# A change to a kernel

A Trainium2 kernel in raw Bass. Each change is traced through the code before it is run; then its result is given, and at the end why.

## The inputs

From the reference program:

~~~python
D_MODEL = 1024
BATCH = 1
SEQ = 256
DEPTH = 1
CHUNK = 64
MEM_LEN = 256
CONV_DIM = D_MODEL
CONV_WIDTH = 3
SB_HEADS = 16
SB_HEAD_DIM = 64
SB_DIM = SB_HEADS * SB_HEAD_DIM
SB_BLOCK = 128
X_HEADS = 4
X_HEAD_DIM = 256
X_DIM = X_HEADS * X_HEAD_DIM
N_BRANCH = 3
D_FF = 4 * D_MODEL
EPS = 1e-6
IN_SPLITS = [CONV_DIM, CONV_DIM, CONV_DIM, SB_DIM, SB_DIM, SB_DIM, X_DIM, N_BRANCH * D_MODEL]
IN_COLS = int(sum(IN_SPLITS))
DEPTH_2 = 2
FOX_HEADS = 8
FOX_HEAD_DIM = 64
FOX_WIDTH = FOX_HEADS * FOX_HEAD_DIM
RET_HEADS = 4
RET_HEAD_DIM = 128
RET_WIDTH = RET_HEADS * RET_HEAD_DIM
MIX_WIDTH = FOX_WIDTH + RET_WIDTH
IN_COLS_2 = 3 * FOX_WIDTH + FOX_HEADS + 4 * RET_WIDTH
D_FF_2 = 4 * D_MODEL
Q_BLOCK = 128
RET_CHUNK = 128
ROPE_BASE = 10000.0
LN_EPS = 1e-5
GN_EPS = 1e-5
DEEPNORM_ALPHA = (2 * DEPTH_2) ** 0.25
DEEPNORM_BETA = (8 * DEPTH_2) ** -0.25
_drawn_inputs = setup_inputs
def setup_inputs(seed=0):
    out = dict(first_inputs(seed))
    for name, value in second_inputs(seed + 1).items():
        if name != "x":
            out[name + "_2"] = value
    return out
def setup_inputs(seed=0):
    import zlib
    import numpy as np
    out = dict(_drawn_inputs(seed))
    spreads = {}
    factors = {'g_mix': 2.689,
     'g_mem': 8.0,
     'q_norm_g': 8.0,
     'k_norm_g': 8.0,
     'g_mlp': 3.034,
     'ret_gn_g_2': 8.0}
    for name, (base, spread) in spreads.items():
        noise = np.random.default_rng([zlib.crc32(name.encode()), seed]).standard_normal(out[name].shape)
        drawn = base * np.exp(spread * noise) if base else spread * noise
        out[name] = __import__('jax').numpy.asarray(drawn.astype(out[name].dtype))
    for name, factor in factors.items():
        out[name] = (out[name] * factor).astype(out[name].dtype)
    return out
~~~

## The kernel

This version passes the check below. Parts that the changes do not touch are left out, as marked.

~~~python
import numpy as np
import concourse.bass as bass
from concourse import mybir
from contextlib import ExitStack
F32 = mybir.dt.float32
F32R = mybir.dt.float32r
ALU = mybir.AluOpType
ACT = mybir.ActivationFunctionType
AX = mybir.AxisListType
P = 128
D = 1024
T = 256
# ... lines 13 to 15 left out
LAYERS = 2
EPS_RMS, EPS_LN, EPS_GN = 1e-6, 1e-5, 1e-5
ALPHA = (2 * LAYERS) ** 0.25
# ... lines 19 to 27 left out
HALVES2 = 50
# ... lines 29 to 34 left out
N_MLP, N_END, N_LN = 0, 1, 2
C_ID, C_PAST, C_KEEP, C_ONE, CONSTS1 = 0, 128, 256, 384, 640
C_COS, C_SIN, C_DECAY, C_CAUSAL, CONSTS2 = 0, 128, 384, 1408, 1792
class Steps:
# ... lines 39 to 43 left out
    def settle(self):
        self.eng.wait_ge(self.sem, self.base + self.n)
def build(nc, mem_t, x_t, x, w1, w2, rows1, rows2, rows3, par1, par2, con1, con2, turns, out):
    with ExitStack() as ctx:
        def sb(name, shape, dt=F32):
            return ctx.enter_context(nc.sbuf_tensor(name, shape, dt))
        def sem(name):
            return ctx.enter_context(nc.semaphore(name))
# ... lines 52 to 88 left out
        X = B2[:, :, :].rearrange("p a t -> p (a t)").rearrange("p (m n) -> p m n", m=2)
# ... lines 90 to 92 left out
        ln_rows = [B[:, :, :].rearrange("p a t -> p (a t)").rearrange("p (r n) -> p r n", r=2)
                   for B in (B3, B1)]
        stats = rs[:, 0, 0:64].rearrange("p (m n) -> p m n", m=2)
# ... lines 96 to 114 left out
        decay = con[:, C_DECAY:C_DECAY + 4 * T].rearrange("p (h n) -> p h n", h=4)
        causal = con[:, C_CAUSAL:C_CAUSAL + 384]
        gate_rows = soft[0:FOX_HEADS, 0, 0:T]
        gate_tmp = soft[0:FOX_HEADS, 1, 0:T]
        decays = rs[:, :, :].rearrange("p a t -> p (a t)")[0:FOX_HEADS, 256:512]
        bias = B6[:, :, :].rearrange("p h (t k) -> p h t k", t=2)
        sb_pt = B7[:, 0:3, :].rearrange("p a t -> p (a t)").rearrange("p (h n) -> p h n", h=2)
        fl = spb[:, 0, :, :]
        fpt = spb[:, 1, :, :]
        gps = ctx.enter_context(nc.psum_tensor("gps", [P, 4, 512], F32))
        aps = ctx.enter_context(nc.psum_tensor("aps", [P, 4, 512], F32))
        raw_loaded = [sem("raw_loaded0"), sem("raw_loaded1")]
        x_piece = [sem(f"x_piece{i}") for i in range(4)]
        w_piece = [sem(f"w_piece{i}") for i in range(8)]
# ... lines 129 to 135 stand in the diff
            hd_sq hd_var hd_log hd_r hd_z hd_tr hd_out up_low
            cx_s cx_max cx_exp cx_p cx_t cx_pt cx_o cx_oe ox_hi ox_lo
            mg mg_tr mg_hi mg_lo ffn_relu ffn_sq ffn_hi hidden
            wf_hi_ready wf_lo_ready f_mm f_top f_gate
            f_sp f_decay f_out f_in0 f_in1 fx_s fx_l fx_max fx_e fx_p fx_t fx_pt fx_o fx_ohi fx_oe
            rt_x rt_tr rt_c rg_sig rg_t rn_s rn_m rn_o gn_v gn_log gn_r gn_n gn_y gn_tr gn_hi gn_lo""".split()
        s = {n: sem(n) for n in names}
        block = ctx.enter_context(nc.Block())
        heads_ends = (MK + 1, MK + 3, XQ + 1, XQ + 3)
        heads = sqh
        hd_sum, hd_v, hd_tmp, hd_r0 = (small[:, i, 8:12] for i in range(4))
        hd_a, hd_r = small[:, 2, 12:16], small[:, 3, 12:16]
        def heads_bank(n, j):
            return aps[:, j if n < 3 else 2 + j, :]
        def acc(m, cp):
            return aps[:, 2 * m + cp, :]
        def wo_acc(m, cp):
            return gps[:, ((1, 2), (3, 0))[m][cp], :]
        def chunk(buf, m, j):
            return buf[:, m, 512 * j:512 * (j + 1)]
# ... lines 156 to 163 left out
        def ahead(n):
            return n % 2 == 0 or n == 2 * LAYERS - 1
        def aheads(n):
            return 2 * sum(ahead(i) for i in range(n))
        def residuals(n):
            return 4 * (N_LN + n) - aheads(n)
# ... lines 170 to 195 left out
        @block.sync
        def _(sp):
# ... lines 198 to 202 left out
            for k in range(KT):
                c = slice(k % 4 * 512, k % 4 * 512 + 512)
                sp.dma_start(raw[:, raw_slot(k // 4), c], w1[k // 4][:, c]).then_inc(w_piece[k], 16)
            sp.dma_start(cst[:, :], con1).then_inc(s["cst_loaded"], 16)
            for k in range(4):
                c = slice(k * 512, k * 512 + 512)
# ... lines 209 to 214 left out
            for k in range(4):
                c = slice(k * 512, k * 512 + 512)
# ... lines 217 to 233 left out
            sp.dma_start(X, x.rearrange("(m p) d -> p m d", p=P)).then_inc(s["x_loaded"], 16)
            def load_main(first, last):
                with sp.Fori(first, last) as i:
# ... lines 237 to 246 left out
            for ly in range(LAYERS):
                h0 = ly * HALVES2 + HALVES1
                def load_pair(i):
                    for a in range(2):
                        load(h0, 2 * i + a, w2[ly * HALVES2 + 2 * i + a])
                def load_rows(i):
                    sp.dma_start(ln_rows[i].rearrange("p r n -> p (r n)"),
# ... lines 254 to 269 left out
                load(h0, LFFN, w2[ly * HALVES2 + LFFN])
                sp.wait_ge(s["rn_o"], 2 * ly + 2)
                load_rows(0)
                load(h0, LFFN + 1, w2[ly * HALVES2 + LFFN + 1])
                sp.wait_ge(s["gn_lo"], 2 * ly + 2)
                load_rows(1)
                if ly + 1 < LAYERS:
                    sp.dma_start(lpar[:, :], par2[ly + 1]).then_inc(s["lpar_loaded"], 16)
                load_pair(10)
                load_pair(11)
                with sp.Fori(12, HALVES2 // 2) as i:
                    for a in range(2):
                        sp.wait_ge(s["lo_ready"], i * 2 + (h0 + a - 1))
                        sp.dma_start(raw[:, a, :], w2[i * 2 + (ly * HALVES2 + a)])\
                          .then_inc(raw_loaded[a], 16)
                if ly + 1 < LAYERS:
                    for a in range(2):
                        load(h0 + HALVES2, LFV + a, w2[(ly + 1) * HALVES2 + a])
            for m in range(2):
                for j in range(2):
                    sp.wait_ge(s["t_z"], 4 * (N_LN + 2 * LAYERS - 2) + 2 * m + j + 1)
                    sp.dma_start(out[m * P:(m + 1) * P, 512 * j:512 * (j + 1)], chunk(X, m, j))\
                      .then_inc(s["out_stored"], 16)
            sp.wait_ge(s["out_stored"], 64)
        @block.scalar
        def _(act):
            st = Steps(act, s["act_step"])
            def split(h0, l, start=False):
                act.wait_ge(raw_loaded[raw_slot(l)], raw_count(h0, l))
                if not start:
                    act.wait_ge(s["gemm_done"], h0 + (l - 3))
                act.activation(w_hi[:, ring(l), :], raw[:, raw_slot(l), :], ACT.Copy)\
                   .then_inc(s["hi_ready"], 1)
            def split_gates(n):
                act.wait_ge(s["lpar_loaded"], 16 * (n + 1))
                act.activation(wf_hi, lpar[:, W_F:PARAMS2], ACT.Copy).then_inc(s["wf_hi_ready"], 1)
            def bank(l, ringsize=3):
# ... lines 307 to 309 left out
            def evac(dst, src, done, scale=1.0):
                act.wait_ge(s["gemm_done"], done)
                act.activation(dst, src, ACT.Copy, scale=scale).then_inc(s["evac"], 1)
            def rsqrt_start(v, tmp, r0, done):
                st.mark(act.activation(tmp, v, ACT.Ln))
                st.settle()
                act.activation(r0, tmp, ACT.Exp, scale=-0.5).then_inc(done, 1)
# ... lines 317 to 322 left out
            def rms_hi(i, q, nbuf, hi):
                act.wait_ge(s["nt"], i * 4 + (q + 1))
                act.activation(hi[:, 2 * q:2 * q + 2, :], nbuf[:, 2 * q:2 * q + 2, 0:T], ACT.Copy)\
                   .then_inc(s["nhi"], 1)
            def turn_hi(n, i, hi):
                m, j = i // 2, i % 2
                act.wait_ge(s["t_tr"], 4 * n + i + 1)
                act.activation(operand(hi, m, j), four(turned(m, j)), ACT.Copy)\
                   .then_inc(s["nhi"], 1)
            def root_start(i, m):
                act.wait_ge(s["t_var"], 2 * i + m + 1)
                st.mark(act.activation(stats[:, m, 18:19], stats[:, m, 14:15], ACT.Ln))
                st.settle()
                act.activation(stats[:, m, 15:16], stats[:, m, 18:19], ACT.Exp, scale=-0.5)\
                   .then_inc(s["t_log"], 1)
            def mlp_norm():
                def squared(m, j):
                    act.wait_ge(s["resid"], 2 * m + j + 1)
                    act.activation(dump[:, j, :], chunk(X, m, j), ACT.Square, scale=1.0 / 32,
                                   accum_out=stats[:, m, 20 + j:21 + j]).then_inc(s["t_sq"], 1)
                squared(0, 0)
                squared(0, 1)
                root_start(0, 0)
                turn_hi(N_MLP, 0, R_hi)
                squared(1, 0)
                squared(1, 1)
                root_start(0, 1)
                turn_hi(N_MLP, 1, R_hi)
# ... lines 351 to 358 stand in the diff
                        if m == 0:
                            split(*amid)
                        turn_hi(N_LN + n, 2 * m + 1, hi)
            def up_low(h, l, uu, a):
                act.wait_ge(s["gemm_done"], h + (l + 1))
                act.wait_ge(s["ffn_sq"], uu - 1)
                for nt in range(2):
                    act.activation(staged[:, a, nt * T:(nt + 1) * T], wide_bank(a, nt)[:, T:2 * T], ACT.Copy)\
                       .then_inc(s["up_low"], 1)
            def up(uu, par_, a):
                act.wait_ge(s["ffn_sq"], uu + 1)
                t0 = 4 * par_ + 2 * a
                act.activation(Q_hi[:, t0:t0 + 2, :], two(hid_s[:, a, :]), ACT.Copy)\
                   .then_inc(s["ffn_hi"], 1)
            def up_relu(h0, l0, ub, m):
                act.wait_ge(s["gemm_done"], h0 + (l0 + m + 1))
# ... lines 375 to 377 left out
            def up_hi(n, ub, m):
                act.wait_ge(s["up_tr"], 2 * n + m + 1)
                act.activation(Q_hi[:, 0:4, m * P:(m + 1) * P], four(turned(0, m)), ACT.Copy)\
                   .then_inc(s["ffn_hi"], 1)
            def ffn(h0, l0, n):
# ... lines 383 to 404 left out
                for a in range(2):
                    up_low(h0, l0 + 26 + a, ub + (14 + a), a)
                    if n < LAYERS:
                        split(h0, l0 + 30 + a)
                    up(ub + (14 + a), 1, a)
                    if n == LAYERS:
                        split(h0, l0 + 30 + a)
                if n < LAYERS:
# ... lines 413 to 415 left out
            def sb_out(i):
                act.wait_ge(s["sb_o"], i + 1)
                act.activation(Q_hi[:, i, :], gps[:, 3, 0:T], ACT.Copy).then_inc(s["sb_ohi"], 1)
            def sb_full(i):
# ... lines 420 to 423 left out
                act.activation(b[:, :, 128:256], aps[:, 0:2, 128:256], ACT.Copy).then_inc(s["sb_full"], 1)
            def sb_logs(i):
# ... lines 426 to 430 left out
                st.settle()
                st.mark(act.activation(soft[:, :, :], soft[:, :, :], ACT.Exp, scale=-1.0))
                st.settle()
# ... lines 434 to 438 left out
            def sb_copy(i):
# ... lines 440 to 442 left out
                act.activation(sb_pt, aps[:, 2:4, 0:384], ACT.Copy).then_inc(s["sb_pt"], 1)
# ... lines 444 to 454 left out
            def cx_out(h):
                act.wait_ge(s["cx_o"], h + 1)
                act.activation(ox[:, 2 * h:2 * h + 2, :], two(aps[:, 2, :]), ACT.Copy)\
                   .then_inc(s["cx_oe"], 1)
            def cx_copy(h):
# ... lines 460 to 462 left out
                act.activation(xpt, aps[:, 3, :], ACT.Copy).then_inc(s["cx_pt"], 1)
            def cx_exp(h):
# ... lines 465 to 467 left out
                for t in range(2):
                    act.activation(xp[:, t, :], aps[:, h % 2, t * T:(t + 1) * T], ACT.Exp,
                                   bias=small[:, 1, 2 * h + t:2 * h + t + 1], scale=1.0 / 16,
# ... lines 471 to 475 left out
            def front_piece(k):
                c = slice(k % 4 * 512, k % 4 * 512 + 512)
                if k % 2 == 0:
                    act.wait_ge(x_piece[k // 2], 16)
                act.activation(Q_hi[:, k, :], B6[:, k, :], ACT.Identity, scale=par[:, G_MIX + k:G_MIX + k + 1])\
# ... lines 481 to 484 left out
                act.activation(w_hi[:, k // 4, c], raw[:, k // 4, c], ACT.Copy)\
                   .then_inc(s["hi_ready" if k % 4 == 3 else "front_hi"], 1)
            def values_out(j):
                for m in range(2):
                    act.wait_ge(s["gemm_done"], 2 * j + 2)
                    act.activation(chunk(vs, m, j), gps[:, 2 * j + m, :], ACT.Identity,
                                   scale=small[:, 3, 2 + m:3 + m]).then_inc(s["evac"], 1)
# ... lines 492 to 494 left out
            for k in range(4):
                c = slice(k * 512, k * 512 + 512)
# ... lines 497 to 500 left out
                act.activation(w_hi[:, ring(2), c], raw[:, raw_slot(2), c], ACT.Copy)\
# ... lines 502 to 521 left out
            for h in range(SQK, FFN1):
# ... lines 523 to 529 left out
                elif h < CC:
                    act.wait_ge(s["gemm_done"], h + 1)
                    for nt in range(2):
                        act.activation(qk_tile(h, nt), qk_bank(h, nt)[:, T:2 * T], ACT.Copy,
                                       scale=(0.125, 1.0)[h % 2]).then_inc(s["qk_low"], 1)
# ... lines 535 to 551 left out
                elif h < XQ:
                    if (h - MV) % 2:
                        for m in range(2):
                            evac(chunk(vx, m, (h - MV) // 2), bank(h - 1 + m), h + 1)
                elif h < WO1:
                    if (h - 36) % 4 == 1:
                        for m in range(2):
                            act.wait_ge(s["gemm_done"], h + 1)
# ... lines 560 to 566 left out
                if h in (GATED["conv"] + 4, WO1):
                    for m in range(2):
                        j = int(h == WO1)
                        act.wait_ge(s["mg_tr"], 2 * j + m + 1)
                        act.activation(operand(Q_hi, m, j), four(merged_turned(m, j)), ACT.Copy)\
# ... lines 572 to 602 left out
                if CV0 <= h < CV0 + 4:
                    i = h - CV0
                    act.wait_ge(s["gemm_done"], XQ)
                    act.wait_ge(s["conv_y"], i + 1)
                    act.activation(R_hi[:, 2 * i:2 * i + 2, :], y[:, 2 * i:2 * i + 2, :], ACT.Copy)\
# ... lines 608 to 617 left out
                if h == GATED["x"] - 1:
                    act.wait_ge(s["gemm_done"], h + 1)
                    act.wait_ge(s["cx_oe"], X_HEADS)
                    for i in range(4):
                        act.activation(Q_hi[:, 2 * i:2 * i + 2, :], ox[:, 2 * i:2 * i + 2, :], ACT.Copy)\
# ... lines 623 to 630 left out
            for ly in range(LAYERS):
                h0 = ly * HALVES2 + HALVES1
                p = 2 * ly
                g0 = h0 - p
                def fox_softplus():
                    act.wait_ge(s["f_gate"], ly + 1)
                    st.mark(act.activation(gate_tmp, gate_rows, ACT.Abs))
                    st.settle()
                    st.mark(act.activation(gate_tmp, gate_tmp, ACT.Exp, scale=-1.0))
                    st.settle()
                    act.activation(gate_tmp, gate_tmp, ACT.Ln, bias=one_col[0:FOX_HEADS, :]).then_inc(s["f_sp"], 1)
                def fox_out(c):
                    act.wait_ge(s["fx_o"], ly * 4 + c + 1)
                    act.activation(Q_hi[:, c, :], gps[:, 3, 0:T], ACT.Copy).then_inc(s["fx_ohi"], 1)
                def fox_copy(c):
                    act.wait_ge(s["fx_t"], ly * 4 + c + 1)
                    act.activation(fpt, aps[:, 2:4, 0:384], ACT.Copy).then_inc(s["fx_pt"], 1)
# ... lines 648 to 656 left out
                def rotated_out(r):
                    act.wait_ge(s["rt_tr"], ly * 4 + r + 1)
                    act.activation((rq if r < 2 else rk)[:, :, (r % 2) * P:(r % 2 + 1) * P],
                                   four(rotated(r)), ACT.Copy).then_inc(s["rt_c"], 1)
                for l in range(LWO):
# ... lines 662 to 665 left out
                    elif l in (LFQ, LFQ2):
                        evac(fq[:, 0:2, :] if l == LFQ else fq[:, 2:4, :], two(ps), done, scale=0.125)
# ... lines 668 to 672 left out
                    elif l == LRG + 1:
                        for m in range(2):
                            act.wait_ge(s["gemm_done"], done)
# ... lines 676 to 679 left out
                    if l == LFV + 1:
# ... lines 681 to 683 left out
                        split(g0, p + l + 4)
# ... lines 685 to 695 left out
                    if l <= LRV and l != LFV + 1:
                        split(g0, p + l + 4)
# ... lines 698 to 701 left out
                split(g0, p + LWO + 3)
                for m in range(2):
# ... lines 704 to 706 left out
                    st.settle()
                    act.activation(gs[:, 36:40], gs[:, 52:56], ACT.Exp, scale=-0.5).then_inc(s["gn_log"], 1)
                for m in range(2):
                    gs = gn_stats[:, m, :]
                    act.wait_ge(s["gn_r"], ly * 2 + m + 1)
                    for h in range(RET_HEADS):
                        c = slice(h * P, (h + 1) * P)
                        ins = act.activation(ro[:, m, c], retention_out(m)[:, c], ACT.Identity,
                                             scale=gs[:, 44 + h:45 + h], bias=gs[:, 48 + h:49 + h])
                    ins.then_inc(s["gn_n"], 1)
                split(g0, p + LFFN)
                for m in range(2):
                    act.wait_ge(s["gn_tr"], ly * 2 + m + 1)
                    act.activation(operand(Q_hi, m, 1), four(retention_turned(m)), ACT.Copy)\
                       .then_inc(s["gn_hi"], 1)
                split(g0, p + LFFN + 1)
                layer_norm(ly * 2, R_hi, (g0, p + LFFN + 2))
                ffn(g0, p + LFFN, ly + 1)
                if ly + 1 < LAYERS:
# ... lines 726 to 732 stand in the diff
            def split(h0, l):
                dve.wait_ge(s["hi_ready"], h0 + (l + 1))
                dve.tensor_tensor(w_lo[:, ring(l), :], raw[:, raw_slot(l), :],
                                  w_hi[:, ring(l), :].bitcast(F32), ALU.subtract)\
                   .then_inc(s["lo_ready"], 1)
            def split_gates(n):
                dve.wait_ge(s["wf_hi_ready"], n + 1)
                dve.tensor_tensor(wf_lo, lpar[:, W_F:PARAMS2], wf_hi.bitcast(F32), ALU.subtract)\
                   .then_inc(s["wf_lo_ready"], 1)
            def two(ap):
                return ap.rearrange("p (a t) -> p a t", a=2)
            def newton(v, r0, a, r, done):
                st.mark(dve.scalar_tensor_tensor(a, v, -0.5, r0, ALU.mult, ALU.mult))
                st.settle()
                st.mark(dve.tensor_tensor(a, a, r0, ALU.mult))
                st.settle()
                ins = dve.scalar_tensor_tensor(r, a, 1.5, r0, ALU.add, ALU.mult)
                if done is None:
                    st.mark(ins)
                    st.settle()
                else:
                    ins.then_inc(done, 1)
            def square_sums(squared):
                dve.wait_ge(s["nsq"], squared)
                st.mark(dve.tensor_tensor(B5[:, 0:4, :], B5[:, 0:4, :], B5[:, 4:8, :], ALU.add))
                st.settle()
                dve.tensor_tensor(B5[:, 0:2, :], B5[:, 0:2, :], B5[:, 2:4, :], ALU.add)\
# ... lines 760 to 764 left out
            def rms_var(i):
                dve.wait_ge(s["nsum"], i + 1)
                dve.tensor_scalar(rs[:, 2, :], aps[:, 3, 0:T], 1.0 / D, EPS_RMS, ALU.mult, ALU.add)\
                   .then_inc(s["nvar"], 1)
                dve.wait_ge(s["nvar"], i + 1)
            def rms_tile(q, src, nbuf, g):
                for k in (2 * q, 2 * q + 1):
                    ins = dve.scalar_tensor_tensor(nbuf[:, k, 0:T], src[:, k, :], g[:, k:k + 1],
                                                   rs[:, 2, :], ALU.mult, ALU.mult)
                ins.then_inc(s["nt"], 1)
            def rms_lo(i, q, nbuf, hi, lo):
                dve.wait_ge(s["nhi"], i * 4 + (q + 1))
                dve.tensor_tensor(lo[:, 2 * q:2 * q + 2, :], nbuf[:, 2 * q:2 * q + 2, 0:T],
                                  hi[:, 2 * q:2 * q + 2, :].bitcast(F32), ALU.subtract)\
# ... lines 779 to 781 left out
            def root(i, m):
                v, r0, a, r = (stats[:, m, c:c + 1] for c in (14, 15, 16, 17))
                dve.wait_ge(s["t_log"], 2 * i + m + 1)
                newton(v, r0, a, r, None)
            def turn_lo(n, i, hi, lo):
                m, j = i // 2, i % 2
                dve.wait_ge(s["nhi"], 4 * (n + 2) + i + 1)
                dve.tensor_tensor(operand(lo, m, j), four(turned(m, j)),
                                  operand(hi, m, j).bitcast(F32), ALU.subtract)\
                   .then_inc(s["nlo"], 1)
            def residual(m, j, out, scale):
                t = chunk(X, m, j)
                if scale is None:
                    ins = dve.tensor_tensor(t, t, out, ALU.add)
                else:
                    ins = dve.scalar_tensor_tensor(t, t, scale, out, ALU.mult, ALU.add)
                ins.then_inc(s["resid"], 1)
            def sum_done(n, m, j, last):
                if m == 0:
                    dve.wait_ge(s["acc_ready"], 2 * n + j + 1)
                else:
                    dve.wait_ge(s["gemm_done"], last - 1 + j)
            def mlp_norm(last):
                def added(m, j):
                    sum_done(N_MLP, m, j, last)
                    residual(m, j, acc(m, j), None)
                def rooted(m):
                    dve.wait_ge(s["t_sq"], 2 * m + 2)
                    st.settle()
                    dve.tensor_scalar(stats[:, m, 14:15], stats[:, m, 20:21], stats[:, m, 21:22],
                                      EPS_RMS, ALU.add, ALU.add).then_inc(s["t_var"], 1)
                    dve.wait_ge(s["t_var"], m + 1)
                    root(0, m)
                def scaled_chunk(m, j):
                    dve.scalar_tensor_tensor(chunk(scaled, m, j), chunk(X, m, j), stats[:, m, 17:18],
                                             g_mlp[:, 512 * j:512 * (j + 1)], ALU.mult, ALU.mult)\
                       .then_inc(s["t_z"], 1)
# ... lines 819 to 834 left out
            def residual_ahead(n, out, products):
                dve.wait_ge(s["gemm_done"], products)
                for j in range(2):
                    dve.scalar_tensor_tensor(out(1, j), chunk(X, 1, j), ALPHA, out(1, j), ALU.mult, ALU.add)\
                       .then_inc(s["summed"], 1)
            def layer_norm(n, out, hi, lo, last, amid=None):
                i = N_LN + n
                g_row, b_row = ln_rows[n % 2][:, 0, :], ln_rows[n % 2][:, 1, :]
                def summed(m, j):
                    return out(m, j) if m and ahead(n) else chunk(X, m, j)
                def added(m, j):
                    sum_done(i, m, j, last)
                    if not (m and ahead(n)):
                        residual(m, j, out(m, j), ALPHA)
                        dve.wait_ge(s["resid"], residuals(n) + 2 * m + j + 1)
                    st.mark(dve.bn_stats(stats[:, m, 6 * j:6 * j + 6], summed(m, j)))
                def centred(m, j):
                    t = chunk(X, m, j)
                    st.mark(dve.scalar_tensor_tensor(t, summed(m, j), stats[:, m, 12:13],
                                                     g_row[:, 512 * j:512 * (j + 1)],
                                                     ALU.subtract, ALU.mult))
                def finished(m, j):
                    t = chunk(X, m, j)
                    dve.scalar_tensor_tensor(t, t, stats[:, m, 17:18], b_row[:, 512 * j:512 * (j + 1)],
                                             ALU.mult, ALU.add).then_inc(s["t_z"], 1)
                def rooted(m):
                    st.settle()
                    st.mark(dve.bn_aggr(stats[:, m, 12:14], stats[:, m, 0:12]))
                    st.settle()
                    dve.tensor_scalar(stats[:, m, 14:15], stats[:, m, 13:14], EPS_LN, None, ALU.add)\
                       .then_inc(s["t_var"], 1)
                    centred(m, 0)
                    dve.wait_ge(s["t_var"], 2 * (1 + n) + m + 1)
                    root(1 + n, m)
# ... lines 869 to 876 stand in the diff
                added(0, 1)
                rooted(0)
                added(1, 0)
                if hi is not None:
                    turn_lo(i, 0, hi, lo)
                added(1, 1)
                rooted(1)
                if hi is not None:
                    turn_lo(i, 2, hi, lo)
                    split(*amid)
                    turn_lo(i, 3, hi, lo)
            def up(n, uu, a):
                for nt in range(2):
                    t = staged[:, a, nt * T:(nt + 1) * T]
                    dve.wait_ge(s["up_low"], 2 * uu + (nt - 3 - 4 * n))
                    ins = dve.tensor_tensor(t, t, wide_bank(a, nt)[:, 0:T], ALU.add)
                ins.then_inc(s["ffn_relu"], 1)
                dve.wait_ge(s["ffn_relu"], uu + 1)
                dve.scalar_tensor_tensor(hid_s[:, a, :], staged[:, a, :], 0.0, staged[:, a, :], ALU.max, ALU.mult)\
                   .then_inc(s["ffn_sq"], 1)
            def up_lo_part(uu, par_, a):
                t0 = 4 * par_ + 2 * a
                dve.wait_ge(s["ffn_hi"], uu + 1)
                dve.tensor_tensor(Q_lo[:, t0:t0 + 2, :], two(hid_s[:, a, :]),
                                  Q_hi[:, t0:t0 + 2, :].bitcast(F32), ALU.subtract)\
                   .then_inc(s["hidden"], 1)
            def up_square(ub, m):
                dve.wait_ge(s["ffn_relu"], ub + m + 1)
                dve.tensor_tensor(hid_s[:, m, :], staged[:, m, :], staged[:, m, :], ALU.mult)\
                   .then_inc(s["ffn_sq"], 1)
            def up_lo(ub, m):
                dve.wait_ge(s["ffn_hi"], ub + m + 1)
                t = Q_lo[:, 0:4, m * P:(m + 1) * P]
                dve.tensor_tensor(t, four(turned(0, m)),
                                  Q_hi[:, 0:4, m * P:(m + 1) * P].bitcast(F32), ALU.subtract)\
                   .then_inc(s["hidden"], 1)
            def ffn(h0, l0, n):
# ... lines 914 to 935 left out
                for a in range(2):
                    up(n, ub + (14 + a), a)
                    if n < LAYERS:
                        split(h0, l0 + 30 + a)
                    up_lo_part(ub + (14 + a), 1, a)
                    if n == LAYERS:
                        split(h0, l0 + 30 + a)
                if n == LAYERS:
                    residual_ahead(2 * n - 1, acc, h0 + (l0 + 26))
                if n < LAYERS:
# ... lines 946 to 948 left out
            def sb_out(i):
                dve.wait_ge(s["sb_ohi"], i + 1)
                dve.tensor_tensor(Q_lo[:, i, :], gps[:, 3, 0:T], Q_hi[:, i, :].bitcast(F32),
                                  ALU.subtract).then_inc(s["sb_olo"], 1)
            def sb_masked(i):
# ... lines 954 to 958 left out
                dve.tensor_tensor(b[:, :, 0:3:2, :], z[:, :, 0:3:2, :],
                                  past.unsqueeze(1).unsqueeze(1).to_broadcast([P, 2, 2, P]), ALU.add)\
                   .then_inc(s["sb_past"], 1)
            def sb_arg(i):
                b = spb[:, i % 2, :, :]
                dve.wait_ge(s["sb_sp"], i + 1)
                dve.scalar_tensor_tensor(soft[:, :, :], b, 0.0, soft[:, :, :], ALU.max, ALU.add)\
                   .then_inc(s["sb_sum"], 1)
                dve.wait_ge(s["sb_sum"], i + 1)
                for hh in range(2):
                    ins = dve.tensor_tensor_scan(soft[:, hh, ::-1], keep[:, ::-1], soft[:, hh, ::-1], 0.0,
                                                 ALU.mult, ALU.add)
                ins.then_inc(s["sb_suffix"], 1)
                dve.wait_ge(s["sb_suffix"], i + 1)
                dve.tensor_tensor(b, b, soft[:, :, :], ALU.subtract).then_inc(s["sb_arg"], 1)
            def head_var(n):
                dve.wait_ge(s["hd_sq"], n + 1)
                dve.tensor_scalar(hd_v, hd_sum, 1.0 / 256, EPS_RMS, ALU.mult, ALU.add).then_inc(s["hd_var"], 1)
            def head_scale(n):
# ... lines 978 to 981 left out
                for m in range(2):
                    for a in range(2):
                        c = 2 * m + a
                        t = heads[:, m, a * T:(a + 1) * T]
                        ins = dve.tensor_scalar(t, t, hd_r[:, c:c + 1], None, ALU.mult)
                ins.then_inc(s["hd_z"], 1)
            def head_gain(n):
# ... lines 989 to 992 left out
                for j in range(2):
                    dve.tensor_scalar(dst[:, 2 * p:2 * p + 2, j, :], two(heads_bank(n, j)),
                                      par[:, g + j:g + j + 1], None, ALU.mult).then_inc(s["hd_out"], 1)
            def cx_max(h):
                dve.wait_ge(s["cx_s"], h + 1)
                st.mark(dve.tensor_reduce(small[:, 0, 2 * h:2 * h + 2], two(aps[:, h % 2, :]),
                                          AX.X, ALU.max))
                st.settle()
                dve.tensor_scalar(small[:, 1, 2 * h:2 * h + 2], small[:, 0, 2 * h:2 * h + 2],
                                  -1.0 / 16, None, ALU.mult).then_inc(s["cx_max"], 1)
            def cx_scale(h):
                dve.wait_ge(s["cx_exp"], 2 * h + 2)
                st.mark(dve.reciprocal(small[:, 3, 2 * h:2 * h + 2], small[:, 2, 2 * h:2 * h + 2]))
                st.settle()
                for t in range(2):
                    ins = dve.tensor_scalar(xp[:, t, :], xp[:, t, :],
                                            small[:, 3, 2 * h + t:2 * h + t + 1], None, ALU.mult)
                ins.then_inc(s["cx_p"], 1)
            def front_piece(k):
                c = slice(k % 4 * 512, k % 4 * 512 + 512)
                dve.wait_ge(s["front_g"], k + 1)
                dve.scalar_tensor_tensor(Q_lo[:, k, :], B6[:, k, :], par[:, G_MIX + k:G_MIX + k + 1],
                                         Q_hi[:, k, :].bitcast(F32), ALU.mult, ALU.subtract)\
# ... lines 1016 to 1020 left out
                dve.tensor_tensor(w_lo[:, k // 4, c], raw[:, k // 4, c], w_hi[:, k // 4, c].bitcast(F32),
                                  ALU.subtract).then_inc(s["lo_ready" if k % 4 == 3 else "front_lo"], 1)
# ... lines 1023 to 1027 left out
            for k in range(4):
                c = slice(k * 512, k * 512 + 512)
# ... lines 1030 to 1033 left out
                dve.tensor_tensor(w_lo[:, ring(2), c], raw[:, raw_slot(2), c], w_hi[:, ring(2), c].bitcast(F32),
                                  ALU.subtract).then_inc(s["lo_ready" if k == 3 else "front_lo"], 1)
# ... lines 1036 to 1039 left out
            dve.tensor_scalar(small[:, 0, 0:2], aps[:, 2, 0:2], 1.0 / D, EPS_RMS, ALU.mult, ALU.add)\
# ... lines 1041 to 1045 left out
            def scaled_half(i):
                dst, factor = ((qs, 0.125), (ks, 1.0))[i]
                h = SQK + i
                dve.wait_ge(s["gemm_done"], h + 1)
                dve.scalar_tensor_tensor(dst[:, 0:2, :], two(gps[:, h % 3, :]), factor, rows(2, 2),
                                         ALU.mult, ALU.mult).then_inc(s["qk_scaled"], 1)
# ... lines 1052 to 1069 left out
            for h in range(SQK, FFN1):
                def scores_sum():
                    for nt in range(2):
                        dve.wait_ge(s["qk_low"], 2 * (h - SQK - 2) + nt + 1)
                        dve.scalar_tensor_tensor(qk_tile(h, nt), qk_bank(h, nt)[:, 0:T], (0.125, 1.0)[h % 2],
                                                 qk_tile(h, nt), ALU.mult, ALU.add).then_inc(s["qk_wide"], 1)
# ... lines 1076 to 1090 left out
                if CH <= h < MK:
# ... lines 1092 to 1095 left out
                    if h < CB:
                        t = u[:, 2 * i:2 * i + 2, 2:T + 2]
                        dve.wait_ge(s["pads"], 1)
                        dve.tensor_tensor(t, t, sg, ALU.mult).then_inc(s["staged_free"], 1)
                        dve.wait_ge(s["staged_free"], staged_n)
                        for tap in (2, 1, 0):
                            for k in (2 * i, 2 * i + 1):
                                wc = par[:, CONVW + 8 * tap + k:CONVW + 8 * tap + k + 1]
                                if tap == 2:
                                    ins = dve.tensor_scalar(y[:, k, :], u[:, k, 2:T + 2], wc, None, ALU.mult)
                                else:
                                    ins = dve.scalar_tensor_tensor(y[:, k, :], u[:, k, tap:T + tap], wc,
                                                                   y[:, k, :], ALU.mult, ALU.add)
                            st.mark(ins)
                            st.settle()
                    else:
                        t = y[:, 2 * i:2 * i + 2, :]
                        dve.tensor_tensor(t, t, sg, ALU.mult).then_inc(s["staged_free"], 1)
                elif 36 <= h < WO1 and (h - 36) % 4 == 3:
                    for m in range(2):
                        dve.wait_ge(s["evac"], h + m)
                        t = chunk(merged, m, (h - 36) // 4 % 2)
                        sg, gg = staged[:, m, :], gate[:, m, :]
                        staged_n += 1
                        if h < GATED["x"]:
                            dve.tensor_tensor(t, sg, gg, ALU.mult).then_inc(s["staged_free"], 1)
                        else:
                            st.mark(dve.tensor_tensor(sg, sg, gg, ALU.mult))
                            st.settle()
                            dve.tensor_tensor(t, t, sg, ALU.add).then_inc(s["staged_free"], 1)
# ... lines 1126 to 1128 left out
                if h in (GATED["conv"] + 4, WO1):
                    for m in range(2):
                        j = int(h == WO1)
                        dve.wait_ge(s["mg_hi"], 2 * j + m + 1)
                        dve.tensor_tensor(operand(Q_lo, m, j), four(merged_turned(m, j)),
                                          operand(Q_hi, m, j).bitcast(F32), ALU.subtract)\
# ... lines 1135 to 1151 left out
                if CV0 <= h < CV0 + 4:
# ... lines 1153 to 1157 left out
                    dve.tensor_tensor(R_lo[:, 2 * i:2 * i + 2, :], y[:, 2 * i:2 * i + 2, :],
                                      R_hi[:, 2 * i:2 * i + 2, :].bitcast(F32), ALU.subtract)\
# ... lines 1160 to 1164 left out
                if h == GATED["x"] - 1:
                    for i in range(4):
                        dve.wait_ge(s["ox_hi"], i + 1)
                        dve.tensor_tensor(Q_lo[:, 2 * i:2 * i + 2, :], ox[:, 2 * i:2 * i + 2, :],
                                          Q_hi[:, 2 * i:2 * i + 2, :].bitcast(F32), ALU.subtract)\
# ... lines 1170 to 1177 left out
            def ended(m, j):
                sum_done(N_END, m, j, HALVES1)
                residual(m, j, acc(m, j), None)
# ... lines 1181 to 1190 left out
            for ly in range(LAYERS):
                h0 = ly * HALVES2 + HALVES1
                p = 2 * ly
                g0 = h0 - p
                e0 = ly * EVACS2 + EVACS1
                def gate_sum():
                    dve.wait_ge(s["f_top"], ly + 1)
                    dve.tensor_tensor(gate_rows, gps[PARAMS2 - W_F:GATE_ROWS, 3, 0:T], gate_rows, ALU.add)\
                       .then_inc(s["f_gate"], 1)
                def fox_decays():
                    dve.wait_ge(s["f_sp"], ly + 1)
                    st.mark(dve.scalar_tensor_tensor(gate_tmp, gate_rows, 0.0, gate_tmp, ALU.min, ALU.subtract))
                    st.settle()
                    dve.tensor_tensor_scan(decays, one_col[0:FOX_HEADS, :].to_broadcast([FOX_HEADS, T]),
                                           gate_tmp, 0.0, ALU.mult, ALU.subtract).then_inc(s["f_decay"], 1)
                def fox_max(c):
# ... lines 1207 to 1211 left out
                    heads = slice(2 * c, 2 * c + 2)
                    scores = aps[:, 0:2, 0:384].rearrange("p h (t k) -> p h t k", t=3)
                    masked = fl.rearrange("p h (t k) -> p h t k", t=3)
                    st.mark(dve.tensor_tensor(masked[:, :, 0:2, :], scores[:, :, 0:2, :],
                                              bias[:, heads, 0:1, :].to_broadcast([P, 2, 2, P]), ALU.add))
                    st.mark(dve.tensor_tensor(masked[:, :, 2, :], scores[:, :, 2, :], bias[:, heads, 1, :], ALU.add))
                    st.settle()
                    diagonal = masked[:, :, 0:3:2, :]
                    block_mask = causal[:, 0:P].unsqueeze(1).unsqueeze(1).to_broadcast([P, 2, 2, P])
                    dve.tensor_tensor(diagonal, diagonal, block_mask, ALU.add).then_inc(s["fx_l"], 1)
                    dve.wait_ge(s["fx_l"], ly * 4 + c + 1)
                    top = small[:, 3, 4 * c:4 * c + 4]
                    dve.tensor_reduce(top[:, 0:3:2], fl[:, :, 0:128], AX.X, ALU.max)
                    st.mark(dve.tensor_reduce(top[:, 1:4:2], fl[:, :, 128:384], AX.X, ALU.max))
                    st.settle()
                    dve.tensor_scalar(small[:, 1, 4 * c:4 * c + 4], top, -1.0, None, ALU.mult)\
                       .then_inc(s["fx_max"], 1)
                def fox_scale(c):
# ... lines 1230 to 1232 left out
                    st.settle()
                    first, second = blocks(r)
                    dve.tensor_tensor(fl[:, :, 0:128], fl[:, :, 0:128], first.to_broadcast([P, 2, P]), ALU.mult)
                    dve.tensor_tensor(fl[:, :, 128:384], fl[:, :, 128:384], second.to_broadcast([P, 2, T]),
                                      ALU.mult).then_inc(s["fx_p"], 1)
                def fox_out(c):
                    dve.wait_ge(s["fx_ohi"], ly * 4 + (c + 1))
                    dve.tensor_tensor(Q_lo[:, c, :], gps[:, 3, 0:T], Q_hi[:, c, :].bitcast(F32),
                                      ALU.subtract).then_inc(s["fx_oe"], 1)
                def rotate(u):
# ... lines 1243 to 1246 left out
                    for d in range(2):
                        st.mark(dve.tensor_tensor(rott[:, :, d, :], x[:, :, 1 - d, :],
                                                  sin_b[:, u % 2, d, :].unsqueeze(1).to_broadcast([P, 4, 64]), ALU.mult))
                    st.settle()
                    st.mark(dve.tensor_tensor(x, x, cos_b[:, u % 2, :].unsqueeze(1).unsqueeze(1)
                                              .to_broadcast([P, 4, 2, 64]), ALU.mult))
                    st.settle()
                    dve.tensor_tensor(x, x, rott, ALU.add).then_inc(s["rt_x"], 1)
                def retention_mask(h):
                    sc = (aps[:, 0, :], aps[:, 1, :], gps[:, 1, :], gps[:, 3, :])[h]
                    dve.wait_ge(s["rn_s"], ly * 4 + h + 1)
                    dve.tensor_tensor(inner[:, h, 0:256], sc[:, 0:256], decay[:, h, :], ALU.mult)
                    ins = dve.tensor_tensor(inner[:, h, 256:384], sc[:, 256:384], decay[:, h, 0:128], ALU.mult)
                    if h % 2:
                        ins.then_inc(s["rn_m"], 1)
                def gated(m):
                    dve.wait_ge(s["rg_sig"], ly * 2 + m + 1)
                    dve.tensor_tensor(rg[:, m, :], gps[:, (LRG + 2 + m) % 3, :], rsig[:, m, :], ALU.mult)\
                       .then_inc(s["rg_t"], 1)
                def scaled_gate(m):
                    dve.wait_ge(s["rg_t"], ly * 2 + m + 1)
                    st.mark(dve.tensor_tensor(rg[:, m, :], rg[:, m, :], gn_row, ALU.mult))
                for l in range(LWO):
                    if l == LFV + 1:
                        gate_sum()
                        split(g0, p + l + 4)
# ... lines 1273 to 1277 left out
                    if l == 5:
                        split(g0, p + l + 3)
# ... lines 1280 to 1291 left out
                    if l <= LRV and l not in (LFV + 1, 4):
                        split(g0, p + l + 4)
# ... lines 1294 to 1297 left out
                def gn_moments(m):
# ... lines 1299 to 1308 left out
                    dve.tensor_scalar(gs[:, 32:36], gs[:, 25:32:2], EPS_GN, None, ALU.add).then_inc(s["gn_v"], 1)
# ... lines 1310 to 1316 left out
                def gn_gated(m):
                    dve.wait_ge(s["gn_n"], ly * 2 + m + 1)
                    dve.tensor_tensor(ro[:, m, :], ro[:, m, :], rg[:, m, :], ALU.mult).then_inc(s["gn_y"], 1)
                def gn_lo(m):
                    dve.wait_ge(s["gn_hi"], ly * 2 + m + 1)
                    dve.tensor_tensor(operand(Q_lo, m, 1), four(retention_turned(m)),
                                      operand(Q_hi, m, 1).bitcast(F32), ALU.subtract).then_inc(s["gn_lo"], 1)
# ... lines 1324 to 1343 left out
        def _(pe):
# ... lines 1345 to 1364 left out
            def rows_first(h0, l, bank_, op_hi, op_lo, split_count=None):
# ... lines 1366 to 1371 left out
                ins.then_inc(s["gemm_done"], 1)
# ... lines 1373 to 1382 left out
            def rows_wide(h0, l, a):
# ... lines 1384 to 1389 left out
                ins.then_inc(s["gemm_done"], 1)
            def scores_wide(h):
# ... lines 1392 to 1405 left out
                ins.then_inc(s["gemm_done"], 1)
# ... lines 1407 to 1427 left out
            def tokens_half(h0, l, g, banks, op_hi, op_lo, second_free=None, freed="evac"):
# ... lines 1429 to 1432 left out
                tokens_part(l, gps[:, banks[1], :], 1, g, op_hi, op_lo, start=(g == 0), stop=(g == 1))\
                    .then_inc(s["gemm_done"], 1)
            def turn(n, i, src, ready, count):
# ... lines 1436 to 1440 left out
                ins.then_inc(s["t_tr"], 1)
# ... lines 1442 to 1447 left out
            def tokens_after_norm(h0, l, n, banks, op_hi, op_lo, src, ready, count):
                for m in range(2):
                    for g in range(2):
# ... lines 1451 to 1456 left out
                        if m == 1:
                            ins.then_inc(s["gemm_done"], 1)
# ... lines 1459 to 1463 left out
            def ffn(h0, l0, n, src, ready, count, after):
# ... lines 1465 to 1469 left out
                def down(h, l, par_, uu, first=False, pause=False):
                    pe.wait_ge(s["hidden"], uu)
                    for a in range(2):
# ... lines 1473 to 1476 left out
                        ins.then_inc(s["gemm_done"], 1)
                def last_down(l, par_, uu):
                    pe.wait_ge(s["hidden"], uu)
                    for m in range(2):
                        for a in range(2):
# ... lines 1482 to 1484 left out
                            ins.then_inc(s["acc_ready" if m == 0 else "gemm_done"], 1)
# ... lines 1486 to 1508 left out
                for m in range(2):
                    if m:
                        pe.wait_ge(s["summed"], aheads(2 * n - 1) + 2)
                    for par_ in range(2):
                        pe.wait_ge(s["hidden"], ub + 14 + 2 * par_)
                        for a in range(2):
# ... lines 1515 to 1518 left out
                            if m:
                                ins.then_inc(s["gemm_done"], 1)
# ... lines 1521 to 1597 left out
            def front_half(g):
# ... lines 1599 to 1617 left out
                ins.then_inc(s["gemm_done"], 1)
# ... lines 1619 to 1642 left out
            third_half(1).then_inc(s["gemm_done"], 1)
# ... lines 1644 to 1650 left out
            for h in range(3, FFN1):
# ... lines 1652 to 1694 left out
                elif h < WO1 + 2:
                    pe.wait_ge(s["lo_ready"], h + 1)
                    for m in range(2):
                        ins = tokens_part(h, acc(m, h - WO1), m, 0, Q_hi, Q_lo, start=True,
                                          hi_ready=(s["mg_lo"], m + 1))
                        if m == 1:
                            ins.then_inc(s["gemm_done"], 1)
                        if h == WO1:
                            turn_merged(1, m)
                elif h == WO1 + 2:
                    for m in range(2):
                        for a in range(2):
# ... lines 1707 to 1710 left out
                            ins.then_inc(s["acc_ready" if m == 0 else "gemm_done"], 1)
# ... lines 1712 to 1739 left out
            for ly in range(LAYERS):
# ... lines 1741 to 1743 left out
                g0 = h0 - p
# ... lines 1745 to 1798 left out
                def w_out():
# ... lines 1800 to 1813 left out
                    tokens_part(p + LWO, wo_acc(1, 0), 1, 0, Q_hi, Q_lo, start=True, stop=True)\
                        .then_inc(s["gemm_done"], 1)
# ... lines 1816 to 1818 left out
                    tokens_part(p + LWO + 1, wo_acc(1, 1), 1, 0, Q_hi, Q_lo, start=True, stop=True)\
                        .then_inc(s["gemm_done"], 1)
                    turn_retention(1)
                    for m in range(2):
                        if m:
                            pe.wait_ge(s["summed"], aheads(2 * ly) + 2)
                        for a in range(2):
# ... lines 1826 to 1831 left out
                            ins.then_inc(s["acc_ready" if m == 0 else "gemm_done"], 1)
# ... lines 1833 to 1890 left out
def shape_constants():
# ... lines 1892 to 1909 left out
    block = np.where(i[None, :] <= i[:, None], 0.0, -3.0e38)
# ... lines 1911 to 1913 left out
def kernel(**inputs):
# ... lines 1915 to 1935 left out
    g0, g1, g2 = (win[:, i * D:(i + 1) * D] for i in (7, 8, 9))
# ... lines 1937 to 1943 left out
    for ly in range(LAYERS):
# ... lines 1945 to 1959 left out
        for ly in range(LAYERS)])
# ... lines 1961 to 1974 left out
~~~

## The check

Each version is built for the chip and then run in the instruction-level simulator with its race detector on. The run must end, and the outputs must be finite and agree with the reference within bounds. A version can fail by a data race, a semaphore race, a deadlock, NaN or inf, wrong values, a read of memory that it has not written, or a refusal by the build. The simulator fills memory that was never written with NaN and refuses most reads of bytes that still belong to an earlier tile.

## Change 1, to the kernel above

~~~diff
--- before.py
+++ after.py
@@ -129,7 +129,7 @@
         names = """qk_low qk_wide zeros front_xlo qk_scaled front_g front_hi front_lo vs_var vs_log vs_scale mem_loaded x_loaded par_loaded cst_loaded con_loaded lpar_loaded out_stored
             hi_ready lo_ready gemm_done evac act_step dve_step pads
             nsq nsum nvar nlog nrow nt nhi nlo resid acc_ready sqsum rows_loaded gn_row_loaded
-            t_sq t_var t_log t_z t_tr summed
+            t_sq t_var t_log t_z t_tr summed t_copied t_minus t_centred
             up_tr
             staged_free conv_y cv_hi cv_lo
             sb_z sb_past sb_full sb_sp sb_sum sb_suffix sb_arg sb_e sb_t sb_pt sb_o sb_ohi sb_olo
@@ -351,8 +351,13 @@
                 split(0, FFN1 + 2)
                 turn_hi(N_MLP, 2, R_hi)
                 turn_hi(N_MLP, 3, R_hi)
-            def layer_norm(n, hi, amid=None):
+            def last_copied(products):
+                act.wait_ge(s["gemm_done"], products)
+                act.activation(chunk(X, 1, 1), acc(1, 1), ACT.Copy).then_inc(s["t_copied"], 1)
+            def layer_norm(n, hi, amid=None, last=None):
                 for m in range(2):
+                    if m and hi is None:
+                        last_copied(last)
                     root_start(1 + n, m)
                     if hi is not None:
                         turn_hi(N_LN + n, 2 * m, hi)
@@ -726,7 +731,16 @@
                     layer_norm(ly * 2 + 1, H_hi, (g0, p + HALVES2 + LFQ))
                     split(g0, p + HALVES2 + LFK)
                 else:
-                    layer_norm(ly * 2 + 1, None)
+                    layer_norm(ly * 2 + 1, None, last=h0 + HALVES2)
+        @block.gpsimd
+        def _(pool):
+            n = 2 * LAYERS - 1
+            t = chunk(X, 1, 1)
+            pool.wait_ge(s["t_copied"], 1)
+            pool.wait_ge(s["t_var"], 2 * (1 + n) + 2)
+            pool.tensor_scalar(t, t, stats[:, 1, 12:13], None, ALU.subtract).then_inc(s["t_minus"], 1)
+            pool.wait_ge(s["t_minus"], 1)
+            pool.tensor_tensor(t, t, ln_rows[n % 2][:, 0, 512:1024], ALU.mult).then_inc(s["t_centred"], 1)
         @block.vector
         def _(dve):
             st = Steps(dve, s["dve_step"])
@@ -869,8 +883,11 @@
                     finished(m, 0)
                     if m and hi is not None:
                         turn_lo(i, 1, hi, lo)
-                    centred(m, 1)
-                    st.settle()
+                    if m and hi is None:
+                        dve.wait_ge(s["t_centred"], 1)
+                    else:
+                        centred(m, 1)
+                        st.settle()
                     finished(m, 1)
                 dve.wait_ge(s["rows_loaded"], 16 * (n + 2))
                 added(0, 0)
~~~

### Trace

1. The diff, in order.
 - Names: three new semaphores, `t_copied`, `t_minus`, `t_centred`.
 - Scalar engine: `last_copied` waits on `gemm_done` and copies `acc(1, 1)` (PSUM, `aps[:, 3, :]`) into `chunk(X, 1, 1)` (SBUF). `layer_norm` gains `last`, and runs the copy at m = 1 when `hi is None`.
 - Scalar call: the last norm passes `last=h0 + HALVES2`.
 - New Pool block: subtract `stats[:, 1, 12:13]`, then multiply by the gain row, in place on `chunk(X, 1, 1)`.
 - Vector `rooted`: at m = 1 with `hi is None`, a wait on `t_centred` replaces `centred(1, 1)` and its settle.

2. Semaphore room. The names string holds roughly 130 names, plus 2 `raw_loaded`, 4 `x_piece` and 8 `w_piece`. Three more stay below the 256 on the core, of which some are reserved. Each new semaphore has one increment and only waits for 1, so no other increment can meet these waits.

3. Which norm is changed? `LAYERS = 2`, so the final call is n = 3. The printed scalar calls pass `R_hi` or `H_hi` except the final one, which passes None. The Pool block uses n = 2·2 − 1 = 3, the same norm, and `ahead(3)` is true. Hence `summed(1, j)` is `out(1, j)`, that is `acc(1, j)` in PSUM: bank 2 of `aps` for j = 0 and bank 3 for j = 1. The vector engine's call is left out, but `residual_ahead(2 * n - 1, acc, ...)` with n = 2 fixes the banks.

4. Is the copied value complete? With ly = 1, `h0 = HALVES2 + HALVES1`, so the copy waits for HALVES1 + 2·50. The final m = 1 products increment `gemm_done` for a = 0 and a = 1, and `sum_done` waits for `last - 1 + j`. For j = 1 this is `last`, the same count. The alpha-scaled residual is already in that bank: `residual_ahead` wrote it and incremented `summed`, and the tensor engine waits `aheads(2 * n - 1) + 2` before m = 1. The copied value is the whole sum.

5. May the copy overwrite `chunk(X, 1, 1)`? The previous reader is `residual_ahead`, with j = 1. Its `summed` increment is awaited by the tensor engine before the m = 1 products, and `gemm_done` at the last count follows those. The overwrite is ordered after that read. In the new version the vector engine next touches this chunk in `finished(1, 1)`, after `t_centred`. No SBUF race here.

6. Pool's first operation. Its tensor is in SBUF, as Pool requires, and written by the copy behind `t_copied`. Its mean comes from `bn_aggr(stats[:, m, 12:14], ...)`. `t_var` counts 2 for the MLP norm and 2 per layer norm: n = 0, 1, 2 bring it to 8, n = 3 gives 9 for m = 0 and 10 for m = 1. Pool waits for 2·4 + 2 = 10. The tenth increment is from a vector instruction issued after `st.settle()` on `bn_aggr`, so column 12 has landed. Later vector and scalar writes go to columns 14 to 18, not 12.

7. Pool's second operation. It waits `t_minus`, which satisfies the completion wait between dependent Pool instructions. The gain row is `ln_rows[1][:, 0, 512:1024]`, within B1. Pool has no direct `rows_loaded` wait; is it a race with the DMA? The vector engine waits `rows_loaded` at 16·5 before `added(0, 0)`, and only later issues the instruction carrying `t_var` = 10. Pool's wait is therefore transitively behind the load. Shape is 128 × 512 on all operands, and the dtype is F32. This question closes.

8. Vector side. The removed settle covered `centred(1, 1)`; its replacement waits for the Pool multiply. `finished(1, 1)` also needs `stats[:, 1, 17:18]`, and `root` calls `newton(..., None)`, which marks and settles it. The bias row is behind `rows_loaded`. Arithmetic remains (sum − mean)·gain, then ·r + bias. Output waits are `t_z` 16 + 4 = 20 for the last chunk, still given by `finished(1, 1)`.

9. Is there a cycle? At m = 1 scalar waits only for matmuls, then for `t_var` 10. The vector engine needs the second `t_log`, which follows the copy on the scalar queue; the copy needs nothing from the vector engine beyond the earlier `summed`. The m = 0 root was started before it. Pool needs the copy and `t_var`. The chain ends, so no deadlock.

10. PSUM access around the new copy. Formerly the scalar engine did not touch `aps` bank 3 in this final norm. The vector engine does `dve.bn_stats(stats[:, m, 6 * j:6 * j + 6], summed(m, j))`, at m = j = 1 a whole-bank read of `aps[:, 3, :]`, after `gemm_done` reaches `last`. The new scalar line reads the same `acc(1, 1)` after the same count. Does anything order these two? The scalar's preceding work is `root_start(4, 0)`, tied to vector m = 0. Its next wait, `t_var` 10, comes after the copy. `t_copied` is awaited by Pool alone, and `added(1, 1)` waits for no copy. Neither order is imposed.

11. Can they overlap? The m = 0 root is served during the m = 1 products when the engines keep pace. Then both engines wait for the same final increment: scalar directly, vector after bank 2's statistics. Each reads 512 elements of bank 3 on all four quadrants. The Trainium skill's PSUM page says that VectorE and ScalarE reading one bank × quadrant together raises PSUM_COLLISION, read against read included, and can return wrong data. Different byte ranges would not help, and here even the bytes coincide.

12. Contrast the neighbouring paired readers: `turn_lo` waits `nhi` after the scalar copy, `up` waits `up_low`, and `gated` waits `rg_sig`. Those waits separate bank users. The new pair has no corresponding edge.

13. Weighing: the SBUF handoff, the Pool chain, the counts and the arithmetic close. The exposed access is the scalar read of `aps` bank 3 against vector `bn_stats` on that bank. If the checker treated read pairs as harmless, the remainder would pass; by the chip's bank rule this is an unordered conflict. The forecast is a PSUM bank conflict, reported as a data race.

Verdict before the run: it fails with a data race (chance of passing: 39 in 100).

### Result

The version failed with a data race.

~~~text
PsumBankConflict: PSUM bank conflict (core 0): Activation READ(aps) and the earlier DVE READ(aps) both use PSUM bank 7, partitions 0-31, and nothing orders them: the earlier instruction is DVE instruction #960 and engine Activation is only synchronized with DVE instructions through #951.
Prior Instruction I-3625 : DVE BNStats wait:S[gemm_done]>=196 out=[dt.float32@rs_set+38:[[768, 128], [1, 6]]] in=[dt.float32@aps_set+1536:[[2048, 128], [1, 512]]]  update:S[dve_step]++1
Current Instruction I-1860 : ACT Activation wait:S[gemm_done]>=196 out=[dt.float32@B2_set+1536:[[2048, 128], [1, 512]]] in=[dt.float32@aps_set+1536:[[2048, 128], [1, 512]], 0, 1, 0] func=ActivationFunctionType.Copy  update:S[t_copied]++1
~~~

## Trying a fix

Step 10 found it: DVE #960 is `bn_stats`, the Activation is the `t_copied` copy, both wait `gemm_done` 196 and read `aps[:, 3, :]`, reported as bank 7. Moving `last_copied` behind `root_start` puts its `t_var` wait, 10, before the copy.

~~~diff
--- before.py
+++ after.py
@@ -357,7 +357,7 @@
             def layer_norm(n, hi, amid=None, last=None):
                 for m in range(2):
+                    root_start(1 + n, m)
                     if m and hi is None:
                         last_copied(last)
-                    root_start(1 + n, m)
                     if hi is not None:
                         turn_hi(N_LN + n, 2 * m, hi)
~~~

The tenth `t_var` increment follows the settled `bn_stats` and `bn_aggr`, so the copy no longer meets a vector read of that bank; `centred(1, 0)` reads the bank before it. No count changes. The vector engine gets `t_log` before it waits on `t_centred`, so no cycle forms. The remaining risk is a hidden fault in the Pool chain on `B2`, `B1` or `stats`, whose orders all appear covered. Chance of passing: 91 in 100.

The patched version passed the check.

The pass confirms that a `t_var` wait ahead of the copy supplies the order that was missing, and that no second fault lay behind it in this check; the patched version was not run on a chip. The patch cures the fault and keeps the copy and both Pool operations. It gives up the copy's chance to overlap the vector statistics, and puts the copy behind the second root's Ln and Exp on the scalar queue. Pool's own `t_var` wait is now implied by `t_copied`, since the copy stands behind the scalar engine's wait for `t_var` 10.

## Why change 1 failed

The deciding rule, printed in the message and on the Trainium skill's PSUM page, is that two engines on one bank × quadrant need an order, even when both only read. Before the change, the final norm had no ScalarE read of that bank: `bn_stats` stood there already, with only VectorE reading the final sums.

A chip is exposed to this fault. Both reads become eligible on the same increment and are likely to overlap (not run); the page reports `PSUM_COLLISION` and mostly wrong data for colliding reads.

The trace in hindsight. The trace's forecast was right. Step 10 decided it by pairing the copy with `bn_stats` and finding that neither waits for the other; step 11 added that read against read still counts. Step 3 rested on the left-out vector call and inferred its banks from `residual_ahead`; the message's `aps_set+1536` confirms bank 3 of `aps`. Step 13's doubt whether the checker counts read pairs is settled: it does. The failing run did not test the SBUF and Pool conclusions of steps 5 to 8. The patched version keeps that chain and passed, which supports them, with the copy now later than in the version that the trace read. The trace named no second fault, and none showed.

To carry over. When a change gives an engine a new read or write of a PSUM bank, list every other engine's access to that bank in the same quadrants, reads included, and find the wait that orders each pair. One `gemm_done` value that releases two engines does not order them against each other.
